# A change to a kernel

A Trainium2 kernel in Tile. Each change is traced through the code before it is run; then its result is given, and at the end why.

## The inputs

From the reference program:

~~~python
D_MODEL = 1024
BATCH = 1
SEQ = 256
DEPTH = 2
CTX_LEN = 256
GRID_W = 64
HEAD_DIM = 64
N_MOD = 9
D_FF = 2816
EPS = 1e-6
NEG_INF = -1e30
NA_HEADS = 4
NA_WIN_H_MAX = 8
NA_WIN_W = 16
NA_QCB = 16
NA_KCB = 32
NA_WIDTH = NA_HEADS * HEAD_DIM
POOL_WINDOWS = (2, 4, 8, 16)
POOL_GROUPS = 4
POOL_WIDTH = 256
POOL_GC = POOL_WIDTH // POOL_GROUPS
GQA_Q_HEADS = 8
GQA_KV_HEADS = 2
GQA_GROUP = GQA_Q_HEADS // GQA_KV_HEADS
GQA_QB = 128
GQA_Q_WIDTH = GQA_Q_HEADS * HEAD_DIM
GQA_KV_WIDTH = GQA_KV_HEADS * HEAD_DIM
ROPE_THETA = 10000.0
OFF_A_Q = 0
OFF_A_K = OFF_A_Q + NA_WIDTH
OFF_A_V = OFF_A_K + NA_WIDTH
OFF_B_U = OFF_A_V + NA_WIDTH
OFF_C_Q = OFF_B_U + POOL_WIDTH
OFF_C_K = OFF_C_Q + GQA_Q_WIDTH
OFF_C_V = OFF_C_K + GQA_KV_WIDTH
D_IN = OFF_C_V + GQA_KV_WIDTH
D_MIX = NA_WIDTH + POOL_WIDTH + GQA_Q_WIDTH
kernel_name = 'hybrid_na_pool_gqa_macaron_dit'
_drawn_inputs = setup_inputs
def setup_inputs(seed: int = 0) -> dict:
    key = jax.random.key(seed)
    ks = jax.random.split(key, 20)
    nrm = jax.random.normal
    f32 = jnp.float32
    return {
        'x': nrm(ks[0], (BATCH, SEQ, D_MODEL), f32),
        'c': nrm(ks[1], (BATCH, D_MODEL), f32),
        'ctx': nrm(ks[2], (BATCH, CTX_LEN, D_MODEL), f32),
        'c_ctx': nrm(ks[3], (D_MODEL,), f32),
        'w_ada': nrm(ks[4], (DEPTH, D_MODEL, N_MOD * D_MODEL), f32) * D_MODEL ** -0.5,
        'b_ada': nrm(ks[5], (DEPTH, N_MOD * D_MODEL), f32) * 0.02,
        'norm_g': 1.0 + 0.05 * nrm(ks[6], (DEPTH, 3, D_MODEL), f32),
        'ffn1_up': nrm(ks[7], (DEPTH, D_MODEL, 2 * D_FF), f32) * D_MODEL ** -0.5,
        'ffn1_down': nrm(ks[8], (DEPTH, D_FF, D_MODEL), f32) * D_FF ** -0.5,
        'ffn2_up': nrm(ks[9], (DEPTH, D_MODEL, 2 * D_FF), f32) * D_MODEL ** -0.5,
        'ffn2_down': nrm(ks[10], (DEPTH, D_FF, D_MODEL), f32) * D_FF ** -0.5,
        'w_in': nrm(ks[11], (DEPTH, D_MODEL, D_IN), f32) * D_MODEL ** -0.5,
        'w_out': nrm(ks[12], (DEPTH, D_MIX, D_MODEL), f32) * D_MIX ** -0.5,
        'na_rpb': nrm(ks[13], (DEPTH, NA_HEADS, 2 * NA_WIN_H_MAX - 1, 2 * NA_WIN_W - 1), f32) * 0.1,
        'pool_w': nrm(ks[14], (DEPTH, POOL_GROUPS, POOL_GC, POOL_GC), f32) * POOL_GC ** -0.5,
        'pool_scale': 1.0 + 0.1 * nrm(ks[15], (DEPTH, POOL_WIDTH), f32),
        'q_norm_g': 1.0 + 0.05 * nrm(ks[16], (DEPTH, HEAD_DIM), f32),
        'k_norm_g': 1.0 + 0.05 * nrm(ks[17], (DEPTH, HEAD_DIM), f32),
        'final_g': 1.0 + 0.05 * nrm(ks[18], (D_MODEL,), f32),
    }
def setup_inputs(seed=0):
    import zlib
    import numpy as np
    out = dict(_drawn_inputs(seed))
    spreads = {}
    factors = {'na_rpb': 8.0, 'q_norm_g': 8.0, 'k_norm_g': 8.0}
    for name, (base, spread) in spreads.items():
        noise = np.random.default_rng([zlib.crc32(name.encode()), seed]).standard_normal(out[name].shape)
        drawn = base * np.exp(spread * noise) if base else spread * noise
        out[name] = __import__('jax').numpy.asarray(drawn.astype(out[name].dtype))
    for name, factor in factors.items():
        out[name] = (out[name] * factor).astype(out[name].dtype)
    return out
~~~

## The kernel

This version passes the check below. Parts that the changes do not touch are left out, as marked.

~~~python
from contextlib import ExitStack
import numpy as np
import concourse.bass as bass
import concourse.tile as tile
from concourse import mybir
from concourse._compat import with_exitstack
F32 = mybir.dt.float32
F32R = mybir.dt.float32r
I32 = mybir.dt.int32
AF = mybir.ActivationFunctionType
ALU = mybir.AluOpType
AX = mybir.AxisListType
D = 1024
KD = 8
TX = 256
NT = 512
DFF = 2816
NEG = -1.0e30
EPS = 1e-6
RSQRT_MAGIC = 1597463007.0 - 4194304.0
FPARTS = [(0, 8), (8, 6), (14, 8)]
RAW_BUFS = 3
T2K = 10
W_BUFS = 7
# ... lines 25 to 33 left out
):
    nc = tc.nc
    PSUM = bass.MemoryType.PSUM
    const = ctx.enter_context(tc.tile_pool(name="const", bufs=1))
    rawp = ctx.enter_context(tc.tile_pool(name="rawp", bufs=RAW_BUFS))
    wp = ctx.enter_context(tc.tile_pool(name="wp", bufs=W_BUFS))
    actp = ctx.enter_context(tc.tile_pool(name="actp", bufs=2))
    tmp = ctx.enter_context(tc.tile_pool(name="tmp", bufs=3))
    small = ctx.enter_context(tc.tile_pool(name="small", bufs=3))
    dramp = ctx.enter_context(tc.tile_pool(name="dramp", bufs=1, space=bass.MemoryType.DRAM))
    ps_mm = ctx.enter_context(tc.tile_pool(name="ps_mm", bufs=5, space=PSUM))
    ps_aux = ctx.enter_context(tc.tile_pool(name="ps_aux", bufs=2, space=PSUM))
    ps_ada = ctx.enter_context(tc.tile_pool(name="ps_ada", bufs=1, space=PSUM))
    PE, ACT, DVE, POOL, SP = nc.tensor, nc.scalar, nc.vector, nc.gpsimd, nc.sync
    hT = const.tile([128, KD, NT], F32, name="hT")
    ident = const.tile([128, 128], F32, name="ident")
    rot = const.tile([128, 128], F32, name="rot")
    rope = const.tile([128, 2, TX], F32, name="rope")
    mask = const.tile([128, 64], mybir.dt.uint32, name="mask")
    ones = const.tile([128, 1], F32, name="ones")
    hind = const.tile([128, 2], F32, name="hind")
    colsA = const.tile([128, 112], F32, name="colsA")
    colsB = const.tile([128, 112], F32, name="colsB")
    sc = const.tile([128, KD, 32], F32, name="sc")
    modT = const.tile([128, 144, 2], F32, name="modT")
    gsc = const.tile([128, 6, KD, 2], F32, name="gsc")
    hgt = const.tile([128, 4, KD, 2], F32, name="hgt")
    bm = const.tile([128, 2048], F32, name="bm")
    edge = const.tile([128, 2, 4, 8], F32, name="edge")
    pwbd = const.tile([128, 2, 128], F32, name="pwbd")
    def mm_bank(dt=F32):
        return ps_mm.tile([128, 512], dt, tag="mm", name="mm")
    def aux_bank():
        return ps_aux.tile([128, 512], F32, tag="aux", name="aux")
    pending = []
    clock = [0.0]
    def later(us, fn):
        pending.append([clock[0] + us, fn])
    def tick(us):
        clock[0] += us
        while True:
            ready = [p for p in pending if p[0] <= clock[0]]
            if not ready:
                return
            p = min(ready, key=lambda q: q[0])
            pending.remove(p)
            p[1]()
    def flush():
        while pending:
            p = min(pending, key=lambda q: q[0])
            pending.remove(p)
            p[1]()
# ... lines 86 to 88 left out
    def add_main(src3, shape, splits):
        stream.append(("main", src3, shape, splits))
    def add_ada(g, k):
        stream.append(("ada", g, k))
    def emit_load():
        item = stream[st["load"]]
        raw = rawp.tile([128, 2048], F32, tag="raw", name="raw")
# ... lines 96 to 116 left out
    raw_wants = []
    def loads():
        while raw_wants and st["raws"] < RAW_BUFS:
            st["raws"] += 1
            raw_wants.pop(0)()
        while st["load"] < len(stream) and st["raws"] < RAW_BUFS:
            emit_load()
    ada_ps = {}
    def ada_quantum(g, k, raw):
        if k == 0:
            ada_ps[g] = ps_ada.tile([128, 512], F32, tag="ada", name="ada")
        ps = ada_ps[g]
        for j in range(4):
            PE.matmul(out=ps[32 * j:32 * j + 32, :], lhsT=sc[:, k, :], rhs=raw[:, j * 512:(j + 1) * 512],
                      start=(k == 0), stop=(k == KD - 1))
        st["raws"] -= 1
        loads()
        if k == KD - 1:
            ada_finish(g)
    def ada_finish(g):
        ps = ada_ps.pop(g)
        sb = tmp.tile([128, 512], F32, tag="t2k", bufs=T2K, name="adasb")
        ACT.copy(out=sb, in_=ps)
        def fin():
# ... lines 141 to 144 left out
            for half in range(2):
                m = 2 * g + half
                l, mod = divmod(m, 9)
                bsrc = colsA[:, mod * 8:mod * 8 + 8] if l == 0 else colsB[:, mod * 8:mod * 8 + 8]
                for s in range(2):
                    DVE.tensor_tensor(
# ... lines 151 to 155 left out
                derived(l, mod)
        later(1.0, fin) if g else fin()
    def derived(l, mod):
        sl = modT[:, l * 72 + mod * 8:l * 72 + mod * 8 + 8, :]
        i = mod // 3
        if mod % 3 == 1:
            o = 72 + i * 8
            DVE.scalar_tensor_tensor(
                out=gsc[:, l * 3 + i], in0=sl, scalar=1.0,
                in1=(colsB if l else colsA)[:, o:o + 8, None].to_broadcast([128, 8, 2]), op0=ALU.add, op1=ALU.mult)
        elif mod in (2, 8):
            DVE.tensor_scalar(out=hgt[:, l * 2 + (mod == 8)], in0=sl, scalar1=0.5, scalar2=None, op0=ALU.mult)
    def next_main(force=False):
        while (force or not st.get("hold")) and st["split"] < len(stream) and stream[st["split"]][0] == "ada" and ("raw", st["split"]) in slots:
            _, g, k = stream[st["split"]]
            raw = slots.pop(("raw", st["split"]))
            later(0.0, lambda g=g, k=k, raw=raw: ada_quantum(g, k, raw))
            st["split"] += 1
        return ("raw", st["split"]) in slots and stream[st["split"]][0] == "main"
    def run_ada():
        i = st["split"]
        if i < len(stream) and stream[i][0] == "ada" and st.get("sub", 0) == 0 and ("raw", i) in slots:
            _, g, k = stream[i]
            st["split"] += 1
            ada_quantum(g, k, slots.pop(("raw", i)))
            tick(0.93)
            return True
        return False
    def emit_split():
        if not next_main(True):
            tick(0.0)
            assert next_main(True)
        i, j = st["split"], st.get("sub", 0)
        _, src, shape, splits = stream[i]
        raw = slots[("raw", i)]
        a, b = shape
        v = raw[:, 0:a * b].rearrange("p (a b) -> p a b", a=a)
        sl = splits[j](v)
        n0, n1 = sl.shape[1], sl.shape[2]
        w = wp.tile([128, 2, 1024], F32R, tag="w", name="w")
        wh = w[:, 0, 0:n0 * n1].rearrange("p (a b) -> p a b", a=n0)
        wl = w[:, 1, 0:n0 * n1].rearrange("p (a b) -> p a b", a=n0)
        ACT.copy(out=wh, in_=sl)
        DVE.tensor_tensor(out=wl, in0=sl, in1=wh.bitcast(F32), op=ALU.subtract)
        slots[("w", st["nslot"])] = (wh, wl)
        st["nslot"] += 1
        st["out"] += 1
        j += 1
        if j == len(splits):
            slots.pop(("raw", i))
            st["raws"] -= 1
            i, j = i + 1, 0
            loads()
        st["split"], st["sub"] = i, j
    st["nslot"] = 0
    st["take"] = 0
    st["look"] = W_BUFS - 1
    def pump():
        while st["out"] < st["look"] and next_main():
            emit_split()
    def take():
        while st["nslot"] <= st["take"]:
            emit_split()
        s = slots.pop(("w", st["take"]))
        st["take"] += 1
        return s
    def done(n=1):
        st["out"] -= n
        pump()
    MM = {512: 0.2138, 256: 0.1079}
    def mm3(ps, pairs, n, start, stop):
        last = len(pairs) - 1
        for i, ((wh, wl), (ah, al)) in enumerate(pairs):
            PE.matmul(out=ps, lhsT=wh, rhs=ah, start=start and i == 0, stop=False)
            PE.matmul(out=ps, lhsT=wh, rhs=al, start=False, stop=False)
            PE.matmul(out=ps, lhsT=wl, rhs=ah, start=False, stop=stop and i == last)
            tick(3 * MM[n])
    def wcol(slot, k, j):
        return slot[0][:, k, j * 128:(j + 1) * 128], slot[1][:, k, j * 128:(j + 1) * 128]
    def acol(a, k, lo, hi):
        return a[:, 0, k, lo:hi], a[:, 1, k, lo:hi]
    accs = {}
    adds = []
    def acc_chunk(vs, k):
        lo, hi = vs[0] * TX, vs[-1] * TX + TX
        if k == 0:
            if 0 in vs:
                accs["sum"] = tmp.tile([128, NT], F32, tag="acc", bufs=1, name="acc")
            for v in vs:
                accs[v] = [accs["sum"][:, v * TX:v * TX + TX]]
            ACT.activation(out=accs["sum"][:, lo:hi], in_=hT[:, k, lo:hi], func=AF.Square)
            return
        sq = tmp.tile([128, NT], F32, tag="t2k", bufs=T2K, name="sq")[:, 0:hi - lo]
        ACT.activation(out=sq, in_=hT[:, k, lo:hi], func=AF.Square)
        if k == KD - 1:
            for v in vs:
                accs[v].append(sq[:, v * TX - lo:v * TX - lo + TX])
        else:
            acc = accs["sum"]
            adds.append(lambda: DVE.tensor_tensor(out=acc[:, lo:hi], in0=acc[:, lo:hi], in1=sq, op=ALU.add))
            later(0.9, lambda: adds and adds.pop(0)())
    def rsqrt(ps, n, scale):
        vv = small.tile([128, 40], F32, tag="rs_v", name="rs_v")[:, 0:n]
        y = small.tile([128, 40], F32, tag="rs_y", name="rs_y")[:, 0:n]
        t = small.tile([128, 40], F32, tag="rs_t", name="rs_t")[:, 0:n]
        DVE.tensor_scalar(out=vv, in0=ps, scalar1=0.5 * scale, scalar2=0.5 * EPS, op0=ALU.mult, op1=ALU.add)
        DVE.tensor_scalar(out=y.bitcast(I32), in0=vv.bitcast(I32), scalar1=-0.5, scalar2=RSQRT_MAGIC, op0=ALU.mult, op1=ALU.add)
        for _ in range(3):
# ... lines 264 to 266 left out
            else:
                DVE.tensor_tensor(out=t, in0=y, in1=y, op=ALU.mult)
                DVE.tensor_tensor(out=t, in0=t, in1=vv, op=ALU.mult)
            DVE.scalar_tensor_tensor(out=y, in0=t, scalar=1.5, in1=y, op0=ALU.subtract, op1=ALU.mult, reverse0=True)
        return y
    rstds = {}
    def stat(v):
        while adds:
            adds.pop(0)()
        ps = aux_bank()
        terms = accs[v]
        for tb in range(2):
            for i, s in enumerate(terms):
                PE.matmul(out=ps[:, tb:tb + 1], lhsT=s[:, tb * 128:(tb + 1) * 128], rhs=ones, start=(i == 0), stop=(i == len(terms) - 1))
        rstds[v] = rsqrt(ps[:, 0:2], 2, 1.0 / D)
    def spread(v):
        rb = aux_bank()
        for tb in range(2):
            PE.matmul(out=rb[:, tb * 128:(tb + 1) * 128], lhsT=rstds[v][:, tb:tb + 1].to_broadcast([128, 128]), rhs=ident, start=True, stop=True)
        return rb
    def apply(v, i, a, pace=0.0, rb=None):
        rb = rb or spread(v)
        cols = slice(v * TX, v * TX + TX)
        l, n = divmod(i, 3)
        ts = {}
        def low(k):
            ah, al = acol(a, k, v * TX, v * TX + TX)
            sh = modT[:, l * 72 + 3 * n * 8 + k, v:v + 1]
            DVE.scalar_tensor_tensor(out=al, in0=ts.pop(k), scalar=sh, in1=ah.bitcast(F32), op0=ALU.add, op1=ALU.subtract)
        def step(k):
            if k < KD:
                t = ts[k] = tmp.tile([128, TX], F32, tag="nt", bufs=3, name="nt")
                DVE.scalar_tensor_tensor(out=t, in0=hT[:, k, cols], scalar=gsc[:, i, k, v:v + 1], in1=rb[:, 0:TX], op0=ALU.mult, op1=ALU.mult)
                ACT.activation(out=acol(a, k, v * TX, v * TX + TX)[0], in_=t, func=AF.Identity, bias=modT[:, l * 72 + 3 * n * 8 + k, v:v + 1])
            if k:
                low(k - 1)
        nxt = [0]
        def upto(k):
            while nxt[0] <= min(k, KD):
                nxt[0] += 1
                step(nxt[0] - 1)
        for k in range(KD + 1):
            if pace and k:
                later(pace * k, lambda k=k: upto(k))
            else:
                upto(k)
        return upto
    def act_tile(dt=F32R):
        t = actp.tile([128, 8192], dt, tag="act", name="act")
        return t.rearrange("p (s k t) -> p s k t", s=2, k=KD)
    def resid(ps, k, v, gate):
        cols = slice(v * TX, v * TX + TX)
        DVE.scalar_tensor_tensor(out=hT[:, k, cols], in0=ps, scalar=gate[:, k, v:v + 1], in1=hT[:, k, cols], op0=ALU.mult, op1=ALU.add)
    def halves(both):
        return (0, 1) if both else (0,)
    def proj_out(src, kl, ppair, gate, both, final, after):
        n = NT if both else TX
        nsl = KD // ppair
        for i in range(nsl - 2 if final else nsl):
            s = take()
            pss = [mm_bank() for _ in range(ppair)]
            for k in range(kl):
                for j in range(ppair):
                    mm3(pss[j][:, 0:n], [(wcol(s, k, j), src(k, 0, n))], n, k == 0, k == kl - 1)
            for j in range(ppair):
                for v in halves(both):
                    resid(pss[j][:, v * TX:v * TX + TX], ppair * i + j, v, gate)
                if final:
                    acc_chunk(halves(both), ppair * i + j)
            done()
        if not final:
            return
        sl = [take() for _ in range(2)]
        for v in halves(both):
            for i in range(2):
                for j in range(ppair):
                    ch = ppair * (nsl - 2 + i) + j
                    ps = mm_bank()
                    mm3(ps[:, 0:TX], [(wcol(sl[i], k, j), src(k, v * TX, v * TX + TX)) for k in range(kl)], TX, True, True)
                    resid(ps[:, 0:TX], ch, v, gate)
                    acc_chunk((v,), ch)
            after(v)
        st["out"] -= 2
        later(6.0, pump)
    def boundary(i):
        a = {}
        did = {}
        def go(v):
            if ("go", v) not in did:
                st_(v)
                did["go", v] = True
                if "t" not in a:
                    a["t"] = act_tile()
                did[v] = apply(v, i, a["t"], 0.8)
        def st_(v):
            if ("st", v) not in did:
                did["st", v] = True
                stat(v)
        def after(v):
            later(1.4, lambda: st_(v))
            later(3.5, lambda: go(v))
        def need(v, k):
            go(v)
            did[v](k + 1)
        a["need"] = need
        return a, after
    def by_halves(sl, a, both, evac, slot_order=False):
        for v in halves(both):
            pss = [mm_bank(), mm_bank()]
            order = [(k, j, b) for k in range(KD) for j in range(2) for b in range(2)]
            if slot_order:
                order.sort(key=lambda o: (o[1], o[0]))
            for k, j, b in order:
                a["need"](v, k)
                mm3(pss[b][:, j * TX:(j + 1) * TX], [(wcol(sl[b][j], k, 0), acol(a["t"], k, v * TX, v * TX + TX))], TX, k == 0 and j == 0, k == KD - 1 and j == 1)
            evac(v, pss)
        done(4)
    def up_evac(pa, pb, g, m, nm, lo, hi):
        shp = "p (m t) -> p m t"
        n = nm * (hi - lo)
        s = tmp.tile([128, 512], F32, tag="t2k", bufs=T2K, name="sil")
        u = tmp.tile([128, 512], F32, tag="t2k", bufs=T2K, name="gf")
        ACT.activation(out=s[:, 0:n], in_=pa[:, 0:n], func=AF.Silu)
        def rest():
            DVE.tensor_tensor(out=u[:, 0:n], in0=s[:, 0:n], in1=pb[:, 0:n], op=ALU.mult)
            uv = u[:, 0:n].rearrange(shp, m=nm)
            gh, gl = g[:, 0, m:m + nm, lo:hi], g[:, 1, m:m + nm, lo:hi]
            ACT.copy(out=gh, in_=uv)
            DVE.tensor_tensor(out=gl, in0=uv, in1=gh.bitcast(F32), op=ALU.subtract)
        return rest
    def ffn(a, gate, both, after, split_first, prep=None):
        n = NT if both else TX
        for pi, (f0, nf) in enumerate(FPARTS):
            if pi == 1 and prep:
                prep()
            g = act_tile()
            m = 0
            if pi == 0 and split_first:
                sl = [take() for _ in range(4)]
                by_halves((sl[0::2], sl[1::2]), a, both, lambda v, pss: up_evac(pss[0], pss[1], g, 0, 2, v * TX, v * TX + TX)(), a.get("first", False))
                m = 2
            while m < nf:
                pa, pb = mm_bank(), mm_bank()
                s = take()
                mm3(pa[:, 0:n], [(wcol(s, k, 0), acol(a["t"], k, 0, n)) for k in range(KD)], n, True, True)
                rest = up_evac(pa, pb, g, m, 1, 0, n)
                done()
                s = take()
                mm3(pb[:, 0:n], [(wcol(s, k, 0), acol(a["t"], k, 0, n)) for k in range(KD)], n, True, True)
                rest()
                done()
                m += 1
            proj_out(lambda k, lo, hi, g=g: acol(g, k, lo, hi), nf, 1, gate, both, pi == 2, after)
    def ffn_stream(up, down, ada=(), first=False):
        ada = list(ada)
        c0 = lambda v: v[:, :, 0:128]
        c1 = lambda v: v[:, :, 128:256]
        def fill():
            if ada:
                add_ada(*ada.pop(0))
        for f0, nf in FPARTS:
            for m in range(0, nf, 2):
                f = (f0 + m) * 128
                for j in range(2):
                    fj = f + j * 128
                    srcs = [up[:, o + fj:o + fj + 128].rearrange("(k p) f -> p k f", p=128) for o in (0, DFF)]
                    add_main(srcs, (KD, 256), [c0, c1])
                    if first and m + j == 0:
                        continue
                    fill()
                    if first and m + j == 5:
                        fill()
            first = False
            for dp in range(4):
                add_main(down[f0 * 128:(f0 + nf) * 128, dp * 256:(dp + 1) * 256].rearrange("(k p) d -> p k d", p=128), (nf, 256), [c0, c1])
        while ada:
            fill()
    def attn_stream(l, ada=()):
        ada = list(ada)
        w = w_in[l]
        c0 = lambda v: v[:, :, 0:128]
        c1 = lambda v: v[:, :, 128:256]
        k0 = lambda v: v[:, 0:4, :]
        k1 = lambda v: v[:, 4:8, :]
        def blk(lo):
            return w[:, lo:lo + 256].rearrange("(k p) f -> p k f", p=128)
        def fill():
            if ada:
                add_ada(*ada.pop(0))
        add_main(blk(256), (KD, 256), [c0, c1])
        add_main(blk(1536), (KD, 256), [c0, c1])
        add_main(blk(0), (KD, 256), [c0, c1])
        add_main(blk(512), (KD, 256), [k0, k1])
        add_main(blk(768), (KD, 256), [k0, k1])
        for j in range(2):
            srcs = [w[:, 1024 + t * 256 + j * 128:1024 + t * 256 + j * 128 + 128].rearrange("(k p) f -> p k f", p=128) for t in range(2)]
            cc = [lambda v, i=i: v.rearrange("p k (t c) -> p (k t) c", t=2)[:, :, i * 64:(i + 1) * 64] for i in range(2)]
            add_main(srcs, (KD, 256), cc)
        for part in range(2):
            for dq in range(2):
                for _ in range((0, 4, len(ada), 0)[2 * part + dq]):
                    fill()
                src = w_out[l][part * 512:(part + 1) * 512, dq * 512:(dq + 1) * 512].rearrange("(k p) d -> p k d", p=128)
                add_main(src, (4, 512), [lambda v: v[:, :, 0:256], lambda v: v[:, :, 256:512]])
    def attn_prep(l):
        if l == 0:
            ACT.dma_start(out=mask, in_=k_mask)
            ACT.dma_start(out=rot, in_=k_rot)
            ACT.dma_start(out=edge, in_=k_edge)
            ACT.dma_start(out=rope, in_=k_rope.rearrange("s p t -> p s t"))
        POOL.memset(bm, NEG)
        POOL.memset(pwbd, 0.0)
        for g in range(4):
            p0 = 64 * (g % 2)
            POOL.dma_start(out=pwbd[p0:p0 + 64, g // 2, p0:p0 + 64], in_=pool_w[l, g])
        tab = dramp.tile([4, 64, 465], F32, tag="tab", name="tab")
        POOL.dma_start(out=tab, in_=bass.AP(tensor=na_rpb.tensor, offset=l * 4 * 465, ap=[[465, 4], [0, 64], [1, 465]]))
        def go():
            braw = rawp.tile([128, 2048], F32, tag="raw", name="braw")
# ... lines 486 to 490 left out
            def ready():
                DVE.copy_predicated(
                    out=bm.rearrange("p (t k) -> p t k", k=64),
                    mask=mask[:, None, :].to_broadcast([128, 32, 64]),
                    data=braw.rearrange("p (t k) -> p t k", k=64))
                st["raws"] -= 1
                loads()
            later(15.0, ready)
        raw_wants.append(go)
    qng = lambda l: colsB[:, 108 + l:109 + l]
    kng = lambda l: colsB[:, 110 + l:111 + l]
    def attention(l, a, both):
# ... lines 503 to 505 left out
        B = actp.tile([128, 8192], F32, tag="act", name="qkv")
        o0 = [0]
        def carve(n, pat, **kw):
            r = B[:, o0[0]:o0[0] + n].rearrange(pat, **kw)
            o0[0] += n
            return r
# ... lines 512 to 519 left out
        A = a["t"]
        bmv = bm.rearrange("p (t h k) -> p t h k", t=2, h=4)
        O = [None]
        sl = [take() for _ in range(4)]
        def rotate(q, n):
            rp = aux_bank()
            rv = rp[:, 0:n * TX].rearrange("p (c t) -> p c t", c=n)
            for i in range(n):
                PE.matmul(out=rv[:, i, :], lhsT=rot, rhs=q[:, i, :], start=True, stop=True)
            t = tmp.tile([128, 512], F32, tag="t2k", bufs=T2K, name="rot_t")
            tv = t[:, 0:n * TX].rearrange("p (c t) -> p c t", c=n)
            DVE.tensor_tensor(out=tv, in0=rv, in1=rope[:, 1:2, :].to_broadcast([128, n, TX]), op=ALU.mult)
            POOL.tensor_tensor(out=q, in0=q, in1=rope[:, 0:1, :].to_broadcast([128, n, TX]), op=ALU.mult)
            def add():
                DVE.tensor_tensor(out=q, in0=q, in1=tv, op=ALU.add)
            later(1.5, add)
        ksq = tmp.tile([128, 512], F32, tag="t2k", bufs=T2K, name="ksq")
        def k_post():
            pst = aux_bank()
            for tb in range(4):
                PE.matmul(out=pst[:, tb * 2:tb * 2 + 2], lhsT=ksq[:, tb * 128:(tb + 1) * 128], rhs=hind, start=True, stop=True)
            rk = rsqrt(pst[:, 0:8], 8, 1.0 / 64)
            rotate(kc[:, 0:TX].rearrange("p (c t) -> p c t", c=1), 1)
            def fin():
                rb = aux_bank()
                for tb in range(4):
                    for g in range(2):
                        PE.matmul(out=rb[64 * g:64 * g + 64, tb * 128:(tb + 1) * 128], lhsT=rk[:, 2 * tb + g:2 * tb + g + 1].to_broadcast([128, 64]), rhs=ident, start=True, stop=True)
                DVE.tensor_tensor(out=kc, in0=kc, in1=rb, op=ALU.mult)
                vt = aux_bank()
                for tb in range(4):
                    PE.transpose(vt[:, tb * 128:(tb + 1) * 128], vcT[:, tb * 128:(tb + 1) * 128], ident)
                ACT.copy(out=vc.rearrange("p b f -> p (b f)"), in_=vt)
            later(4.0, fin)
        def evac_k(v, pss):
            lo, hi = v * TX, v * TX + TX
            ACT.copy(out=ka[:, :, lo:hi], in_=pss[0].rearrange("p (c t) -> p c t", c=2))
            ACT.activation(out=kc[:, lo:hi], in_=pss[1][:, 0:TX], func=AF.Copy, scale=kng(l))
            ACT.activation(out=ksq[:, lo:hi], in_=pss[1][:, 0:TX], func=AF.Square)
            ACT.copy(out=vcT[:, lo:hi], in_=pss[1][:, TX:NT])
        by_halves((sl[0:2], sl[2:4]), a, True, evac_k)
        later(2.5, k_post)
        for j in range(2):
            s = take()
            ps = mm_bank()
            mm3(ps[:, 0:nx], [(wcol(s, k, 0), acol(A, k, 0, nx)) for k in range(KD)], nx, True, True)
            ACT.activation(out=qa[:, j, 0:nx], in_=ps[:, 0:nx], func=AF.Copy, scale=0.125)
            done()
        def token_major(dst, n):
            s0, s1 = take(), take()
            for tb in range(n):
                ps = mm_bank()
                for k in range(KD):
                    s = s0 if k < 4 else s1
                    mm3(ps[:, 0:TX], [(acol(A, k, tb * 128, tb * 128 + 128), (s[0][:, k % 4, :], s[1][:, k % 4, :]))], TX, k == 0, k == KD - 1)
                    if k % 4 == 3:
                        yield
                (ACT.copy if tb % 2 else DVE.tensor_copy)(out=dst[:, tb, :], in_=ps[:, 0:TX])
            done(2)
        for _ in token_major(va, 4):
            pass
        pmd = [tmp.tile([128, 512], F32, tag="t2k", bufs=T2K, name="pmd") for _ in range(2)]
        for b in range(2):
            ACT.dma_start(out=pmd[b].rearrange("p (g t) -> p g t", g=4), in_=k_pool[b])
        rq8 = small.tile([128, 40], F32, tag="rq8", bufs=1, name="rq8")
        PT = {}
        def rows(kind, h):
            if kind == "na":
                return 64 * (h % 2), qa[:, h // 2], ka[:, h // 2]
            return 64 * (h // 4), qc[:, h % 4], kc
        def scores(br, kind, hs, t):
            S = [mm_bank() for _ in hs]
            for tt in ((t,) if br == "x" else (0, 1)):
                for i, h in enumerate(hs):
                    p0, q, k = rows(kind, h)
                    q0 = tt * 128 + (0 if br == "x" else TX)
                    PE.matmul(out=S[i] if br == "x" else S[i][:, tt * TX:(tt + 1) * TX], lhsT=q[p0:p0 + 64, q0:q0 + 128],
                              rhs=k[p0:p0 + 64, (0 if br == "x" else TX):NT], start=True, stop=True)
            tick(1.7)
            return [soft(br, kind, h, t, S[i]) for i, h in enumerate(hs)]
        def soft(br, kind, h, t, S):
            n = 1 if br == "x" else 2
            w = 512 // n
            nm = small.tile([128, 8], F32, tag="nm", bufs=6, name="nm")
            P = tmp.tile([128, 512], F32, tag="t2k", bufs=T2K, name="P")
            if br == "x" and kind == "na":
                DVE.tensor_tensor(out=S[:, 0:TX], in0=S[:, 0:TX], in1=bmv[:, t, h, :], op=ALU.add)
            DVE.tensor_reduce(out=nm[:, 0:n], in_=S.rearrange("p (n k) -> p n k", n=n), axis=AX.X, op=ALU.max, negate=True)
            rq = None
            if kind == "gqa":
                rq = rq8[:, t * 8 + h:t * 8 + h + 1] if br == "x" else rq8[:, 16 + h:16 + h + 9:8]
                DVE.tensor_tensor(out=nm[:, 0:n], in0=nm[:, 0:n], in1=rq, op=ALU.mult)
            for i in range(n):
                kw = dict(scale=rq[:, i:i + 1]) if rq is not None else {}
                ACT.activation(out=P[:, i * w:(i + 1) * w], in_=S[:, i * w:(i + 1) * w], func=AF.Exp, bias=nm[:, i:i + 1], accum_out=nm[:, 2 + i:3 + i], **kw)
            def norm():
                DVE.reciprocal(out=nm[:, 4:4 + n], in_=nm[:, 2:2 + n])
                for i in range(n):
                    DVE.tensor_scalar(out=P[:, i * w:(i + 1) * w], in0=P[:, i * w:(i + 1) * w], scalar1=nm[:, 4 + i:5 + i], scalar2=None, op0=ALU.mult)
            return P, norm
        def flip(br, kind, hs, t, Ps):
            nkb = 4 if br == "x" else 2
            for h, (P, _) in zip(hs, Ps):
                key = (br, kind, h // 2)
                if key not in PT:
                    PT[key] = [wp.tile([128, 2, nkb, TX], F32, tag="w", name="PT"), 0]
                pt = PT[key][0]
                tp = aux_bank()
                if br == "x":
                    for kb in range(4):
                        PE.transpose(tp[:, kb * 128:(kb + 1) * 128], P[:, kb * 128:(kb + 1) * 128], ident)
                    dst, src = pt[:, h % 2, :, t * 128:(t + 1) * 128], tp.rearrange("p (b t) -> p b t", b=4)
                else:
                    for kb in range(2):
                        for tt in range(2):
                            PE.transpose(tp[:, kb * TX + tt * 128:kb * TX + (tt + 1) * 128], P[:, tt * TX + kb * 128:tt * TX + (kb + 1) * 128], ident)
                    dst, src = pt[:, h % 2].rearrange("p b t -> p (b t)"), tp
                tick(0.45)
                ACT.copy(out=dst, in_=src)
                PT[key][1] += 1
                if PT[key][1] == nkb:
                    if O[0] is None:
                        ready.append(key)
                    else:
                        later(0.9, lambda key=key: pv(*key))
        ready = []
        def pv(br, kind, hp):
# ... lines 647 to 650 left out
            for kb in range(nkb):
                for i in range(2):
                    h = 2 * hp + i
                    vv, f0 = (va, h * 64) if kind == "na" else (vc, (h // 4) * 64)
                    PE.matmul(out=ps[64 * i:64 * i + 64, 0:TX], lhsT=vv[:, kb + 2 * v, f0:f0 + 64], rhs=pt[:, i, kb, :], start=(kb == 0), stop=(kb == nkb - 1))
            tick(0.43 * nkb)
            ch = hp if kind == "na" else 4 + hp
            oh, ol = acol(O[0], ch, v * TX, v * TX + TX)
            ACT.copy(out=oh, in_=ps[:, 0:TX])
            DVE.tensor_tensor(out=ol, in0=ps[:, 0:TX], in1=oh.bitcast(F32), op=ALU.subtract)
        def run(jobs, fill):
            prev = None
            for job in jobs + [None]:
                cur = (job, scores(*job)) if job else None
                fill()
                if prev:
                    for _, norm in prev[1]:
                        norm()
                    fill()
                    flip(*prev[0], prev[1])
                prev = cur
        qst = []
        def rest_in():
            yield from token_major(u, nb)
            qst.append(ps_ada.tile([128, 512], F32, tag="ada", name="qst") if False else mm_bank())
            for j in range(2):
                sl = [take(), take()]
                for i in range(2):
# ... lines 679 to 681 left out
                    for k in range(KD):
                        mm3(ps[:, 0:nx], [((wq[0][:, k], wq[1][:, k]), acol(A, k, 0, nx))], nx, k == 0, k == KD - 1)
                        if k % 2 == 1 and k < KD - 1:
                            yield
                    done()
                    ACT.activation(out=qc[:, cchunk, 0:nx], in_=ps[:, 0:nx], func=AF.Copy, scale=qng(l))
                    sq = tmp.tile([128, 512], F32, tag="t2k", bufs=T2K, name="qsq")
                    ACT.activation(out=sq[:, 0:nx], in_=ps[:, 0:nx], func=AF.Square)
                    def qstat(sq=sq, cchunk=cchunk):
                        for tb in range(nb):
                            o = tb * 8 + cchunk
                            PE.matmul(out=qst[0][:, o:o + 5:4], lhsT=sq[:, tb * 128:(tb + 1) * 128], rhs=hind, start=True, stop=True)
                    later(3.0, qstat)
                    yield
                later(3.0, lambda j=j: rotate(qc[:, 2 * j:2 * j + 2, 0:TX], 2))
        gate = modT[:, l * 72 + 40:l * 72 + 48, :]
        def rest_out():
            for i in range(4):
                s = take()
                for j in range(2):
                    ps = mm_bank()
                    for k in range(4):
                        mm3(ps[:, 0:nx], [(wcol(s, k, j), acol(O[0], k, 0, nx))], nx, k == 0, k == 3)
                        if k % 2 == 1:
                            yield
                    for v in halves(both):
                        resid(ps[:, v * TX:v * TX + TX], 2 * i + j, v, gate)
                done()
        def pooled(v):
            ps = mm_bank()
            pv_ = ps.rearrange("p (c t) -> p c t", c=2)
            for g in range(4):
# ... lines 714 to 716 left out
                for tb in range(2):
                    PE.matmul(out=o[:, tb * 128:(tb + 1) * 128], lhsT=ug[tb], rhs=pmd[tb][:, g * 128:(g + 1) * 128], start=(g < 2 and tb == 0), stop=False)
                PE.matmul(out=o[:, 128:136], lhsT=ug[0], rhs=edge[:, 0, g, :], start=False, stop=False)
                PE.matmul(out=o[:, 120:128], lhsT=ug[1], rhs=edge[:, 1, g, :], start=False, stop=(g >= 2))
            tick(1.7)
            y = tmp.tile([128, 512], F32, tag="t2k", bufs=T2K, name="y")
            ACT.copy(out=y, in_=ps)
            def fin():
                ps2 = mm_bank()
                for ch in range(2):
                    PE.matmul(out=ps2[:, ch * TX:(ch + 1) * TX], lhsT=pwbd[:, ch, :], rhs=y[:, ch * TX:(ch + 1) * TX], start=True, stop=True)
                for ch in range(2):
                    s = colsB[:, 104 + 2 * l + ch:105 + 2 * l + ch]
                    oh, ol = acol(O[0], 2 + ch, v * TX, v * TX + TX)
                    ACT.activation(out=oh, in_=ps2[:, ch * TX:(ch + 1) * TX], func=AF.Copy, scale=s)
                    DVE.scalar_tensor_tensor(out=ol, in0=ps2[:, ch * TX:(ch + 1) * TX], scalar=s, in1=oh.bitcast(F32), op0=ALU.mult, op1=ALU.subtract)
            later(1.5, fin)
        def steps(gen, us):
            t0 = clock[0]
            while clock[0] < t0 + us:
                if next(gen, "end") == "end":
                    return
        st["look"] = W_BUFS - 3
        st["hold"] = True
        gen = rest_in()
        run([("x", "na", (2 * hp, 2 * hp + 1), t) for hp in range(2) for t in range(2)], lambda: steps(gen, 2.6))
        for _ in gen:
            pass
        st["look"] = 2
        O[0] = act_tile()
        def rq_ready():
            rq = rsqrt(qst[0][:, 0:nb * 8], nb * 8, 1.0 / 64)
            DVE.tensor_scalar(out=rq8[:, 0:nb * 8], in0=rq, scalar1=0.125, scalar2=None, op0=ALU.mult)
        later(3.5, rq_ready)
        for key in ready:
            pv(*key)
        pooled(0)
        if both:
            run([("c", "na", (2 * hp, 2 * hp + 1), 0) for hp in range(2)], lambda: None)
            pooled(1)
        tick(2.0)
        gen = rest_out()
        started = [0]
        def fill():
            started[0] += 1
            if started[0] % 2 and started[0] > 2 or not run_ada():
                steps(gen, 1.2)
            pump()
        jobs = [("x", "gqa", (c4, c4 + 4), t) for c4 in range(4) for t in range(2)]
        if both:
            jobs += [("c", "gqa", (c4, c4 + 4), 0) for c4 in range(4)]
        run(jobs, fill)
        for _ in gen:
            pass
        flush()
        st["hold"] = False
        st["look"] = W_BUFS - 1
        pump()
        return O[0]
    def w_out_phase(l, O, both, after):
        gate = modT[:, l * 72 + 40:l * 72 + 48, :]
        proj_out(lambda k, lo, hi: acol(O, 4 + k, lo, hi), 4, 2, gate, both, True, after)
    ada_all = [[(g, k) for k in range(KD)] for g in range(9)]
    for q in ada_all[0]:
        add_ada(*q)
    ffn_stream(ffn1_up[0], ffn1_down[0], ada_all[1] + ada_all[2], True)
    attn_stream(0, ada_all[3])
    ffn_stream(ffn2_up[0], ffn2_down[0], ada_all[4] + ada_all[5])
    ffn_stream(ffn1_up[1], ffn1_down[1], ada_all[6] + ada_all[7])
    attn_stream(1, ada_all[8])
    ffn_stream(ffn2_up[1], ffn2_down[1])
    with tc.manual_schedule():
        rowsA = tmp.tile([128, 512], F32, tag="t2k", bufs=T2K, name="rowsA")[:, 0:128]
        rowsB = tmp.tile([128, 512], F32, tag="t2k", bufs=T2K, name="rowsB")[:, 0:128]
        r128 = lambda ap: ap.rearrange("(r f) -> r f", f=128)
        SP.dma_start(out=rowsA[96:104, :], in_=r128(c[0]))
        ACT.dma_start(out=rowsA[104:112, :], in_=r128(c_ctx))
        SP.dma_start(out=ident, in_=k_ident)
        ACT.dma_start(out=rowsA[0:72, :], in_=r128(b_ada[0]))
        POOL.dma_start(out=rowsA[72:96, :], in_=norm_g[0].rearrange("n (r f) -> (n r) f", f=128))
        xin = actp.tile([128, 8192], F32, tag="act", name="xin")
        xv = xin[:, 0:4096].rearrange("p (b d) -> p b d", b=4)
        for b in range(2):
            SP.dma_start(out=xv[:, b, :], in_=x[0, b * 128:(b + 1) * 128, :])
        DVE.memset(ones, 1.0)
        DVE.memset(hind, 0.0)
        DVE.memset(hind[0:64, 0:1], 1.0)
        DVE.memset(hind[64:128, 1:2], 1.0)
        DVE.memset(sc, 0.0)
        loads()
        ACT.dma_start(out=rowsB[0:72, :], in_=r128(b_ada[1]))
        ACT.dma_start(out=rowsB[72:96, :], in_=norm_g[1].rearrange("n (r f) -> (n r) f", f=128))
        ACT.dma_start(out=rowsB[96:104, :], in_=r128(final_g))
        ACT.dma_start(out=rowsB[104:108, :], in_=pool_scale.rearrange("l (r f) -> (l r) f", f=128))
        for i in range(2):
            ACT.dma_start(out=rowsB[108:110, i * 64:(i + 1) * 64], in_=q_norm_g)
            ACT.dma_start(out=rowsB[110:112, i * 64:(i + 1) * 64], in_=k_norm_g)
        pa = aux_bank()
        PE.transpose(pa[:, 0:112], rowsA[0:112, :], ident[0:112, 0:112])
        DVE.tensor_copy(out=colsA, in_=pa[:, 0:112])
        for i in range(2):
            ACT.activation(out=sc[:, :, i], in_=colsA[:, 96 + 8 * i:104 + 8 * i], func=AF.Silu)
        def load_pair(v, k2):
            ps = mm_bank()
            for j in range(2):
                for b in range(2):
                    PE.transpose(ps[:, j * TX + b * 128:j * TX + (b + 1) * 128], xv[:, 2 * v + b, (2 * k2 + j) * 128:(2 * k2 + j + 1) * 128], ident)
            dst = hT[:, 2 * k2:2 * k2 + 2, v * TX:v * TX + TX]
            DVE.tensor_copy(out=dst, in_=ps.rearrange("p (c t) -> p c t", c=2))
            sq = tmp.tile([128, 512], F32, tag="t2k", bufs=T2K, name="sq0")
            ACT.activation(out=sq.rearrange("p (c t) -> p c t", c=2), in_=dst, func=AF.Square)
            if k2 in (0, 3):
                accs.setdefault(v, []).extend([sq[:, 0:TX], sq[:, TX:NT]])
                accs["pair"] = accs["pair"] if k2 else sq
            else:
                acc = accs["pair"]
                DVE.tensor_tensor(out=acc, in0=acc, in1=sq, op=ALU.add)
        def first_ada(n):
            for _ in range(n):
                _, g, k = stream[st["split"]]
                raw = slots.pop(("raw", st["split"]))
                st["split"] += 1
                ada_quantum(g, k, raw)
        for k2 in range(4):
            load_pair(0, k2)
        first_ada(3)
        stat(0)
        first_ada(2)
        pb = aux_bank()
        PE.transpose(pb[:, 0:112], rowsB[0:112, :], ident[0:112, 0:112])
        DVE.tensor_copy(out=colsB, in_=pb[:, 0:112])
        rb0 = spread(0)
        first_ada(3)
        for b in range(2):
            SP.dma_start(out=xv[:, 2 + b, :], in_=ctx_in[0, b * 128:(b + 1) * 128, :])
        a = {"t": act_tile(), "first": True}
        st["look"] = 2
        pump()
        ups = {0: apply(0, 0, a["t"], 0.0, rb0)}
        def more(n):
            st["look"] = n
            pump()
        later(1.0, lambda: more(W_BUFS - 1))
        def ctx_half():
            for k2 in range(4):
                load_pair(1, k2)
            later(3.0, lambda: stat(1))
        def ctx_apply():
            if 1 not in ups:
                ups[1] = apply(1, 0, a["t"], 0.0)
        def need(v, k):
            if v:
                ctx_apply()
            ups[v](k + 1)
        a["need"] = need
        later(4.0, ctx_half)
        later(9.0, ctx_apply)
        for l in range(2):
            both = l == 0
            nxt, after = boundary(3 * l + 1)
            ffn(a, hgt[:, 2 * l], True, after, True, lambda l=l: attn_prep(l))
            O = attention(l, nxt, both)
            nxt2, after2 = boundary(3 * l + 2)
            w_out_phase(l, O, both, after2)
            if not both:
                flush()
            if l == 0:
                a, after3 = boundary(3)
                ffn(nxt2, hgt[:, 1], True, after3, True)
            else:
                ffn(nxt2, hgt[:, 3], False, lambda v: None, True)
        flush()
        stat(0)
        rf = rstds[0]
        res = actp.tile([128, 8192], F32, tag="act", name="res")
        rv = res[:, 0:2048].rearrange("p (b d) -> p b d", b=2)
        gv = res[:, 2048:4096].rearrange("p (k t) -> p k t", k=KD)
        for k in range(KD):
            ACT.activation(out=gv[:, k, :], in_=hT[:, k, 0:TX], func=AF.Copy, scale=colsB[:, 96 + k:97 + k])
        for hd in range(2):
            for b in range(2):
                ps = mm_bank()
                for j in range(4):
                    PE.transpose(ps[:, j * 128:(j + 1) * 128], gv[:, 4 * hd + j, b * 128:(b + 1) * 128], ident)
                DVE.tensor_scalar(out=rv[:, b, hd * 512:(hd + 1) * 512], in0=ps, scalar1=rf[:, b:b + 1], scalar2=None, op0=ALU.mult)
                SP.dma_start(out=out[0, b * 128:(b + 1) * 128, hd * 512:(hd + 1) * 512], in_=rv[:, b, hd * 512:(hd + 1) * 512])
def _constants():
    ident = np.eye(128, dtype=np.float32)
    rot = np.zeros((128, 128), np.float32)
    for f in range(128):
        i = f % 32
        if i < 16:
            rot[f + 16, f] = -1.0
        else:
            rot[f - 16, f] = 1.0
    pos = np.arange(256)
    inv = (np.float32(10000.0) ** (-np.arange(0, 32, 2, dtype=np.float32) / np.float32(32))).astype(np.float32)
    ar = (pos // 64).astype(np.float32)[:, None] * inv[None]
    ac = (pos % 64).astype(np.float32)[:, None] * inv[None]
# ... lines 916 to 929 left out
    edge = np.stack([pool[0:128, :, 128:136], pool[128:256, :, 120:128]], axis=1)
    return {"k_ident": ident, "k_rot": rot, "k_rope": rope, "k_mask": mask, "k_pool": np.ascontiguousarray(blocks), "k_edge": np.ascontiguousarray(edge)}
_INS = ['x', 'c', 'ctx', 'c_ctx', 'w_ada', 'b_ada', 'norm_g', 'ffn1_up', 'ffn1_down', 'ffn2_up', 'ffn2_down',
        'w_in', 'w_out', 'na_rpb', 'pool_w', 'pool_scale', 'q_norm_g', 'k_norm_g', 'final_g']
_CONST = ['k_ident', 'k_rot', 'k_rope', 'k_mask', 'k_pool', 'k_edge']
_OUTS = [((1, 256, 1024), 'float32')]
def kernel(**inputs):
# ... lines 937 to 941 left out
    for name in _INS + _CONST:
        a = np.ascontiguousarray(inputs[name] if name in inputs else consts[name])
        arrays[f"in_{name}_dram"] = a
        args.append(nc.dram_tensor(f"in_{name}_dram", a.shape, mybir.dt.from_np(a.dtype), kind="ExternalInput").ap())
    for i, (shape, dtype) in enumerate(_OUTS):
        dt = mybir.dt.from_np(np.dtype(dtype))
        args.append(nc.dram_tensor(f"out_{i}_dram", shape, dt, kind="ExternalOutput").ap())
# ... lines 949 to 954 left out
~~~

## The check

Each version is built for the chip and then run in the instruction-level simulator with its race detector on. The run must end, and the outputs must be finite and agree with the reference within bounds. A version can fail by a data race, a semaphore race, a deadlock, NaN or inf, wrong values, a read of memory that it has not written, or a refusal by the build. The simulator fills memory that was never written with NaN and refuses most reads of bytes that still belong to an earlier tile. Tile gives a tile its slot at its first write; tiles of one tag take their slots in the order in which the code first writes them, while other ready work may be reordered; a deadlock over slots is found when the kernel is built.

## Change 1, to the kernel above

~~~diff
--- before.py
+++ after.py
@@ -431,10 +431,8 @@
                     fj = f + j * 128
                     srcs = [up[:, o + fj:o + fj + 128].rearrange("(k p) f -> p k f", p=128) for o in (0, DFF)]
                     add_main(srcs, (KD, 256), [c0, c1])
-                    if first and m + j == 0:
-                        continue
                     fill()
-                    if first and m + j == 5:
+                    if first and m + j in (0, 5):
                         fill()
             first = False
             for dp in range(4):
@@ -777,9 +775,9 @@
         gate = modT[:, l * 72 + 40:l * 72 + 48, :]
         proj_out(lambda k, lo, hi: acol(O, 4 + k, lo, hi), 4, 2, gate, both, True, after)
     ada_all = [[(g, k) for k in range(KD)] for g in range(9)]
-    for q in ada_all[0]:
+    for q in ada_all[0][0:6]:
         add_ada(*q)
-    ffn_stream(ffn1_up[0], ffn1_down[0], ada_all[1] + ada_all[2], True)
+    ffn_stream(ffn1_up[0], ffn1_down[0], ada_all[0][6:8] + ada_all[1] + ada_all[2], True)
     attn_stream(0, ada_all[3])
     ffn_stream(ffn2_up[0], ffn2_down[0], ada_all[4] + ada_all[5])
     ffn_stream(ffn1_up[1], ffn1_down[1], ada_all[6] + ada_all[7])
@@ -796,14 +794,19 @@
         POOL.dma_start(out=rowsA[72:96, :], in_=norm_g[0].rearrange("n (r f) -> (n r) f", f=128))
         xin = actp.tile([128, 8192], F32, tag="act", name="xin")
         xv = xin[:, 0:4096].rearrange("p (b d) -> p b d", b=4)
-        for b in range(2):
-            SP.dma_start(out=xv[:, b, :], in_=x[0, b * 128:(b + 1) * 128, :])
+        loads()
+        for b in range(4):
+            SP.dma_start(out=xv[:, b, :], in_=(x, ctx_in)[b // 2][0, b % 2 * 128:(b % 2 + 1) * 128, :])
         DVE.memset(ones, 1.0)
         DVE.memset(hind, 0.0)
         DVE.memset(hind[0:64, 0:1], 1.0)
         DVE.memset(hind[64:128, 1:2], 1.0)
         DVE.memset(sc, 0.0)
-        loads()
+        pa = aux_bank()
+        PE.transpose(pa[:, 0:112], rowsA[0:112, :], ident[0:112, 0:112])
+        DVE.tensor_copy(out=colsA, in_=pa[:, 0:112])
+        for i in range(2):
+            ACT.activation(out=sc[:, :, i], in_=colsA[:, 96 + 8 * i:104 + 8 * i], func=AF.Silu)
         ACT.dma_start(out=rowsB[0:72, :], in_=r128(b_ada[1]))
         ACT.dma_start(out=rowsB[72:96, :], in_=norm_g[1].rearrange("n (r f) -> (n r) f", f=128))
         ACT.dma_start(out=rowsB[96:104, :], in_=r128(final_g))
@@ -811,11 +814,6 @@
         for i in range(2):
             ACT.dma_start(out=rowsB[108:110, i * 64:(i + 1) * 64], in_=q_norm_g)
             ACT.dma_start(out=rowsB[110:112, i * 64:(i + 1) * 64], in_=k_norm_g)
-        pa = aux_bank()
-        PE.transpose(pa[:, 0:112], rowsA[0:112, :], ident[0:112, 0:112])
-        DVE.tensor_copy(out=colsA, in_=pa[:, 0:112])
-        for i in range(2):
-            ACT.activation(out=sc[:, :, i], in_=colsA[:, 96 + 8 * i:104 + 8 * i], func=AF.Silu)
         def load_pair(v, k2):
             ps = mm_bank()
             for j in range(2):
@@ -837,40 +835,39 @@
                 raw = slots.pop(("raw", st["split"]))
                 st["split"] += 1
                 ada_quantum(g, k, raw)
+        first_ada(3)
         for k2 in range(4):
             load_pair(0, k2)
-        first_ada(3)
+        first_ada(1)
         stat(0)
-        first_ada(2)
+        for k2 in range(4):
+            load_pair(1, k2)
+        first_ada(1)
+        stat(1)
         pb = aux_bank()
         PE.transpose(pb[:, 0:112], rowsB[0:112, :], ident[0:112, 0:112])
         DVE.tensor_copy(out=colsB, in_=pb[:, 0:112])
-        rb0 = spread(0)
-        first_ada(3)
-        for b in range(2):
-            SP.dma_start(out=xv[:, 2 + b, :], in_=ctx_in[0, b * 128:(b + 1) * 128, :])
+        first_ada(1)
         a = {"t": act_tile(), "first": True}
         st["look"] = 2
-        pump()
+        emit_split()
+        emit_split()
+        rb0 = spread(0)
+        first_ada(2)
         ups = {0: apply(0, 0, a["t"], 0.0, rb0)}
         def more(n):
             st["look"] = n
             pump()
         later(1.0, lambda: more(W_BUFS - 1))
-        def ctx_half():
-            for k2 in range(4):
-                load_pair(1, k2)
-            later(3.0, lambda: stat(1))
         def ctx_apply():
             if 1 not in ups:
-                ups[1] = apply(1, 0, a["t"], 0.0)
+                ups[1] = apply(1, 0, a["t"], 0.8)
         def need(v, k):
             if v:
                 ctx_apply()
             ups[v](k + 1)
         a["need"] = need
-        later(4.0, ctx_half)
-        later(9.0, ctx_apply)
+        later(4.0, ctx_apply)
         for l in range(2):
             both = l == 0
             nxt, after = boundary(3 * l + 1)
~~~

### Trace

1. The diff, hunk by hunk.
 - `ffn_stream`: the `continue` at `m + j == 0` goes, and the extra `fill()` now runs for `m + j in (0, 5)`. This alters stream indices.
 - Stream set-up: six g=0 items lead, and `ada_all[0][6:8]` is prepended to the fill list.
 - Prologue: `loads()` moves ahead of the x DMAs (tag "raw"). All four `xv` blocks are loaded in one loop. The `pa`/`colsA`/`sc` chain moves ahead of the rowsB DMAs (tag "aux").
 - Middle: the order becomes `first_ada(3)`, x half, 1, `stat(0)`, ctx half, 1, `stat(1)`, `pb`, 1, two `emit_split()`, `spread(0)`, `first_ada(2)`, apply. This touches tags t2k, mm, aux, ada, rs_*, w and act.
 - `ctx_half` goes. `ctx_apply` is due at 4.0 with pace 0.8.

2. Stream indices. New: 0–5 are (0,0)..(0,5), 6 is main0, the two fills put (0,6) at 7 and (0,7) at 8, 9 is main1, and 10 is (1,0). Old: 0–7 ada, 8 main0, 9 main1, 10 (1,0). For part 0 the new fill count is 2+1+1+1+1+2+1+1 = 10, namely (0,6), (0,7) and all of g=1. The old count was 0+1+1+1+1+2+1+1 = 8, all of g=1. From index 9 onward the two streams are identical. `in` binds tighter than `and`, so the condition reads as intended.

3. Does each `first_ada` find an ada item with its raw present? The printed loop `st["raws"] < RAW_BUFS` allows 3 outstanding; most of `emit_load` is left out, so its queue is not judged. Initial loads bring 0, 1, 2. Each quantum does `st["raws"] -= 1` and `loads()`, so consuming 0..5 (3+1+1+1) brings 3..8. Then split = 6, which is main, and ("raw", 6) is in slots. The KeyError suspicion closes there.

4. First `emit_split()`: `next_main(True)` sees "main" and returns True; sub goes 0 to 1 and out is 1. Second: `j == len(splits)` with 2 splits, raw 6 is popped, item 9 is loaded, split = 7 and out = 2. `first_ada(2)` pops 7 (k=6) and 8 (k=7), loading 10 and 11. Afterwards split = 9, out = 2, nslot = 2, which is the state the old `pump()` with look 2 reached. No `tick` runs in between, so the clock is still 0.

5. Accumulation in the ada bank. `start=(k == 0)` comes at item 0 and `stop` at item 8. Is anything else started in that bank meanwhile? `ps_ada` is its own pool with one bank; transposes use mm and `stat`/`spread` use aux. The Trainium skill's PSUM page says a first matmul clears bits only in its own bank and written quadrants. The four j outputs sit at partitions 0, 32, 64 and 96, so they are separate. The order k = 0..7 holds.

6. Are `sc`, `colsA` and `colsB` written before their readers? `DVE.memset(sc, 0.0)` precedes the Silu writes, which precede `first_ada(3)`. `rowsA` and `ident` DMAs precede the `pa` transpose. `colsB` is filled from `pb` before anything reads it. `ada_finish(0)` calls `fin()` at once because g is 0; `derived(0,1)` writes `gsc[:, 0]` from `colsA`, and apply comes after it. Some of `fin` is left out, but it ran after `spread(0)` before as well, so the order of `rb0` against it is unchanged.

7. `xv` contents. For b = 0..3 the source is x, x, ctx, ctx with rows 0:128, 128:256, 0:128, 128:256. `load_pair(1, ...)` reads `xv[:, 2]` and `xv[:, 3]`. Each [128, 1024] block matches. Nothing unwritten is read; Tile tracks the DMA dependencies.

8. Act tag, bufs 2: xin takes one slot, `a["t"]` the second, written by apply. The third act tile is `g` in `ffn`, needing xin's release. Its last readers are the `load_pair(1, 3)` transposes, now wholly before the FFN. This dependency only moves earlier, so no cycle arises.

9. t2k, bufs 10: rowsA, rowsB, four sq for v=0, four for v=1 make ten; adasb is the eleventh. rowsA is released after the `pa` transpose, which is already issued, and the v=0 squares after `stat(0)`. Slots exist without depending on later code. `accs["pair"]` is replaced at `load_pair(1, 0)`; does that break `stat(0)`? It has already read `accs[0]`, a separate list. Each list has four terms: the two halves of the pair sum and those of the k2 = 3 square.

10. rs_y, bufs 3: `rstds[0]` is read by `spread(0)` after `stat(1)` allocated a second y. Two live tiles fit three slots. Is `rstds[1]` still held at 4.0? The next printed `rsqrt` caller is the boundary's stat, much later, in `proj_out`'s `after`.

11. Aux, bufs 2: pa, stat0, stat1, pb each have their reader issued immediately. rb0 is fully consumed by unpaced `apply(0, ...)`. rb1 is live from 4.0 to about 10.4. One other aux tile can pass through the second bank at a time, the arrangement `boundary` also has. A cycle would need two further simultaneous aux tiles, and none is printed in the first FFN.

12. Does paced apply finish before v=1 reads? The v=0 pass is 32 × 0.3237 = 10.4 µs. For v=1, k=0, `need` calls `ctx_apply` if absent, then `ups[1](1)`, which runs step 0 and step 1, and step 1 does `low(0)`. Middle, k=4: `upto(5)` does `low(4)`. Last, k=7: `upto(8)` does only `low(7)`. Both hi and lo of chunk k are written ahead of the matmul in program order. Late paced callbacks find `nxt` past k and do nothing. The nt tag has 3 slots and at most two are live. `a["t"]` is passed by value, so later rebinding of `a` is harmless. The second half of `hT` is complete before the FFN starts.

13. Engine queues. On ACT, the Silu waits for `colsA`, which depends on rowsA DMAs issued earlier, some by ACT itself; rowsB follows. On SP, the four x/ctx DMAs follow the first three raw loads, which wait for no slot. Later raw loads wait on quanta or splits already issued. No circular wait shows.

14. Weighing: no fault was found, and from index 9 on, the state matches the previous stream. The riskiest new access is the v=1 read of a paced `a["t"]`, closed by `ups[v](k + 1)` in `need`. What remains uncertain lies in the omitted `emit_load` and `fin` lines. The forecast is a pass.

Verdict before the run: it passes the check (chance of passing: 92 in 100).

### Result

The version passed the check.

## Why change 1 passed

A near version read memory that it had not written, or went out of bounds:

~~~text
RuntimeError: Attempt to read data for sbuf tensor hgt_96 (id: 18) accessed memory that's uninitialized
~~~

From that version to this one:

~~~diff
--- before.py
+++ after.py
@@ -433,5 +433,5 @@
                     add_main(srcs, (KD, 256), [c0, c1])
                     fill()
-                    if first and m + j == 0:
+                    if first and m + j in (0, 5):
                         fill()
             first = False
~~~

The weakest place is the deadline of group 1. In `ada_finish`, `m = 2 * g + half`, so g=1 covers mod 2, and `elif mod in (2, 8)` writes `hgt[:, 0]`. The first reader is `resid` in `proj_out` of part 0.

Part 0 has eight up mains, `m + j` 0 to 7, each with one `fill()`. Moving (0,6) and (0,7) into the list makes ten quanta due before the part's down mains: those two and all eight of g=1. `if first and m + j in (0, 5):` gives 8 + 2 = 10, so (1,7) stands ahead of the first down main. That main is split only after the quantum is queued. The eight `mm3` calls on its first split tick about 5.13, past the 0.0 and 1.0 delays, before the first `resid`.

The near version has `m + j == 0`: 8 + 1 = 9. There (1,7) falls behind four down mains (eight splits) and an up main, beyond the look-ahead of six. Group 1 is unfinished when `resid` reads the gate. The message names uninitialized `hgt_96`; its first read in the code is of slice 0. The rule comes from the code's stream order and the checker's message: emit the writer before the reader.

On a chip. No chip run of this version is shown, and a pass in the simulator leaves that open.

The trace in hindsight. The forecast was right. Step 2 decided it: ten fills, and a stream identical from index 9, so g=1 still ends before the down mains. It did not name the read of `hgt` in `resid`, which sets that deadline. Step 5's "transposes use mm" is not true of `pb`, whose transpose uses aux; that is still another pool than `ps_ada`.

Step 12 is false at "`ups[1](1)`, which runs step 0 and step 1". `apply` runs step 0 itself. `ctx_apply` fires at 13 × 0.3237 = 4.21, step 7 is due at 9.81, and v=1 starts at 10.36, so that call finds steps 0 to 7 done. Its later claims fall with it: step 8 runs from its callback at 33 × 0.3237 = 10.68, so `low(4)` and `low(7)` are done before `need` asks for k=4 and k=7. The paced callbacks do the work and the `need` calls for v=1 do none, the reverse of "Late paced callbacks find `nxt` past k and do nothing".

Step 11's "to about 10.4" is late: the last read of `rb` is step 7, not step 8.

Step 13's claims about raw loads on SP rest on left-out lines of `emit_load`. The pass settles that doubt and step 14's about `fin` for the simulator only.

To carry over. When work items move between a leading block and a list spread through a load stream, recount the fill slots up to the first consumer of each group's last result, here ten before part 0's down mains.
